# A change to a kernel

A Trainium2 kernel in raw Bass. Each change is traced through the code before it is run; then its result is given, and at the end why.

## The inputs

From the reference program:

~~~python
D_MODEL = 1024
BATCH = 1
SEQ = 512
DEPTH = 1
GRID_W = 64
CTX_LEN = 256
N_MOD = 6
NORM_EPS = 1e-6
FOURIER_GROUPS = 4
FOURIER_GROUP_DIM = 64
FOURIER_WIDTH = FOURIER_GROUPS * FOURIER_GROUP_DIM
DIFF_HEADS = 6
DIFF_HEAD_DIM = 64
DIFF_VALUE_DIM = 2 * DIFF_HEAD_DIM
DIFF_QK_WIDTH = DIFF_HEADS * 2 * DIFF_HEAD_DIM
DIFF_V_WIDTH = DIFF_HEADS * DIFF_VALUE_DIM
IN_WIDTH = FOURIER_WIDTH + 2 * DIFF_QK_WIDTH + DIFF_V_WIDTH
MIX_WIDTH = FOURIER_WIDTH + DIFF_V_WIDTH
QUERY_BLOCK = 128
ROPE_BASE = 10000.0
ROPE_AXIS_DIM = DIFF_HEAD_DIM // 2
N_EXPERTS = 64
TOP_K = 8
N_EXPERT_GROUPS = 8
TOP_K_GROUPS = 4
D_EXPERT = 256
ROUTED_SCALE = 2.5
EXPERT_BLOCK = 128
kernel_name = "hybrid_fourier_diffattn_moe_dit"
_drawn_inputs = setup_inputs
def setup_inputs(seed: int = 0) -> dict:
    key = jax.random.key(seed)
    ks = jax.random.split(key, 26)
    def nrm(k, shape, scale):
        return jax.random.normal(k, shape, jnp.float32) * scale
    def gain(k, shape):
        return 1.0 + 0.1 * jax.random.normal(k, shape, jnp.float32)
    d = D_MODEL
    return {
        "x": nrm(ks[0], (BATCH, SEQ, d), 1.0),
        "c": nrm(ks[1], (BATCH, d), 1.0),
        "ctx": nrm(ks[2], (BATCH, CTX_LEN, d), 1.0),
        "c_ctx": nrm(ks[3], (d,), 1.0),
        "w_mod": nrm(ks[4], (DEPTH, d, N_MOD * d), d ** -0.5),
        "b_mod": nrm(ks[5], (DEPTH, N_MOD * d), 0.02),
        "g_attn_pre": gain(ks[6], (DEPTH, d)),
        "g_attn_post": gain(ks[7], (DEPTH, d)),
        "w_in": nrm(ks[8], (DEPTH, d, IN_WIDTH), d ** -0.5),
        "w_fourier": nrm(ks[9], (DEPTH, FOURIER_GROUPS, FOURIER_GROUP_DIM, FOURIER_GROUP_DIM), FOURIER_GROUP_DIM ** -0.5),
        "lambda_q1": nrm(ks[10], (DEPTH, DIFF_HEAD_DIM), 0.1),
        "lambda_k1": nrm(ks[11], (DEPTH, DIFF_HEAD_DIM), 0.1),
        "lambda_q2": nrm(ks[12], (DEPTH, DIFF_HEAD_DIM), 0.1),
        "lambda_k2": nrm(ks[13], (DEPTH, DIFF_HEAD_DIM), 0.1),
        "g_subln": gain(ks[14], (DEPTH, DIFF_VALUE_DIM)),
        "w_out": nrm(ks[15], (DEPTH, MIX_WIDTH, d), MIX_WIDTH ** -0.5),
        "g_ffn_pre": gain(ks[16], (DEPTH, d)),
        "g_ffn_post": gain(ks[17], (DEPTH, d)),
        "w_router": nrm(ks[18], (DEPTH, d, N_EXPERTS), d ** -0.5),
        "router_bias": nrm(ks[19], (DEPTH, N_EXPERTS), 0.01),
        "w_gate": nrm(ks[20], (DEPTH, N_EXPERTS, d, D_EXPERT), d ** -0.5),
        "w_up": nrm(ks[21], (DEPTH, N_EXPERTS, d, D_EXPERT), d ** -0.5),
        "w_down": nrm(ks[22], (DEPTH, N_EXPERTS, D_EXPERT, d), D_EXPERT ** -0.5),
        "ws_gate": nrm(ks[23], (DEPTH, d, D_EXPERT), d ** -0.5),
        "ws_up": nrm(ks[24], (DEPTH, d, D_EXPERT), d ** -0.5),
        "ws_down": nrm(ks[25], (DEPTH, D_EXPERT, d), D_EXPERT ** -0.5),
    }
def setup_inputs(seed=0):
    import zlib
    import numpy as np
    out = dict(_drawn_inputs(seed))
    spreads = {}
    factors = {}
    for name, (base, spread) in spreads.items():
        noise = np.random.default_rng([zlib.crc32(name.encode()), seed]).standard_normal(out[name].shape)
        drawn = base * np.exp(spread * noise) if base else spread * noise
        out[name] = jnp.asarray(drawn.astype(out[name].dtype))
    for name, factor in factors.items():
        out[name] = (out[name] * factor).astype(out[name].dtype)
    return out
~~~

## The kernel

This version passes the check below. Parts that the changes do not touch are left out, as marked.

~~~python
import math
from contextlib import ExitStack
import concourse.bass as bass
from concourse import mybir
F32 = mybir.dt.float32
I32 = mybir.dt.int32
U32 = mybir.dt.uint32
ALU = mybir.AluOpType
ACT = mybir.ActivationFunctionType
AX = mybir.AxisListType.X
P = 128
D = 1024
KC = D // P
NLAT, NCTX = 512, 256
NT = NLAT // P
# ... lines 16 to 18 left out
HEADS, HD = 6, 64
VD = 2 * HD
QKW = HEADS * VD
NE, TOPK, NGRP, TOPG = 64, 8, 8, 4
# ... lines 23 to 28 left out
UNITS = HEADS * NT
U = 4
MAXOV = NLAT * TOPK // P - 1
TURNS = NE // U + MAXOV
SPAN, SPANS = 6, 8
assert SPAN * SPANS >= TURNS - 1
NB = (TURNS + 1) * U
SKIP = 100000.0
GU_W = KC * DE
WBUF = 3 * GU_W
# ... lines 39 to 41 left out
C_ID, C_TRI, C_IOTA, C_LT, C_V, C_CC, C_SC = 0, 128, 256, 448, 512, 544, 672
C_MAP = 800
C_ROW = 802
C_ALL = 803
def at(index, size):
    return slice(index, index + size) if isinstance(index, int) else bass.ds(index, size)
# ... lines 48 to 50 left out
def build(nc, A):
    ctx = ExitStack()
    sb = lambda name, shape, dt=F32: ctx.enter_context(nc.sbuf_tensor(name, shape, dt))
    sem = lambda name: ctx.enter_context(nc.semaphore(name))
    with ctx:
# ... lines 56 to 60 left out
        freg = sb("freg", [P, 2560])
        grow = sb("grow", [P, 2, D])
        const = sb("const", [P, C_ALL])
# ... lines 64 to 67 left out
        gain = sb("gain", [P, 4, KC])
        modc = sb("modc", [P, 6, KC, 2])
        scl1 = sb("scl1", [P, KC, 2])
        rowc = sb("rowc", [P, 4, KC])
# ... lines 72 to 77 left out
        take = sb("take", [P, U], I32)
        put = sb("put", [P, U, 4], I32)
        ps = ctx.enter_context(nc.psum_tensor("ps", [P, 8, 512], F32))
# ... lines 81 to 89 left out
        qreg = heap[:, 0:2 * WBUF]
# ... lines 91 to 98 left out
        gsum, rank, idxf, skf, wkf, pf, bf = (rt[:, 1792 + 32 * i:1824 + 32 * i] for i in range(7))
        slots = rt[:, 0:5 * NB].bitcast(I32).rearrange("p (b k) -> p b k", k=5)
        steer = rt[0:1, 1408:1408 + NB + 3].bitcast(I32)
        table = rt[:, 1024:1024 + 2 * NB]
# ... lines 103 to 126 left out
        iota = const[:, C_IOTA:C_IOTA + NB]
# ... lines 128 to 131 left out
        dve_step, pool_step = sem("dve_step"), sem("pool_step")
# ... lines 133 to 136 left out
        mod_done, mod_ready = sem("mod_done"), sem("mod_ready")
# ... lines 138 to 149 left out
        pv_done, o_copied, o_square, o_rms, o_normed = sem("pv_done"), sem("o_copied"), sem("o_square"), sem("o_rms"), sem("o_normed")
        ot_done, ot_out = sem("ot_done"), sem("ot_out")
        rowc_ready, row_done = sem("rowc_ready"), sem("row_done")
# ... lines 153 to 159 left out
        place_ready, places, table_copied, table_spread, xg_zero = (
            sem(n) for n in ("place_ready", "places", "table_copied", "table_spread", "xg_zero"))
        hot_ready, hot_used, slots_ready, steer_ready = sem("hot_ready"), sem("hot_used"), sem("slots_ready"), sem("steer_ready")
        sgu_done, s_gate, s_up, s_mid, smt_done, smt_out, sy_done, sy_out = (
            sem(n) for n in ("sgu_done", "s_gate", "s_up", "s_mid", "smt_done", "smt_out", "sy_done", "sy_out"))
        w_in = [sem(f"w_in{s}") for s in range(U)]
        take_ready, put_ready = sem("take_ready"), sem("put_ready")
# ... lines 167 to 190 left out
        def item_landed(eng, name):
            i = place[name]
            eng.wait_ge(item_in[i % NFRONT], 16 * (i // NFRONT + 1))
# ... lines 194 to 239 left out
        def proj_plan():
# ... lines 241 to 243 left out
            for i, (c, t) in enumerate(proj_units):
# ... lines 245 to 248 left out
                if rope:
# ... lines 250 to 276 left out
                    def pool_step_(e, c=c, width=width, slot=slot, n=n_rope):
# ... lines 278 to 280 left out
                        e.tensor_tensor(a, a, b, ALU.add).then_inc(rope_sum, 1)
# ... lines 282 to 326 left out
        def _(sp):
            col = lambda a: a.rearrange("(p c) -> p c", c=KC)
            sp.dma_start(colc[:, 0], col(A["c"][0])).then_inc(cond_in, 16)
            sp.dma_start(colc[:, 1], col(A["c_ctx"])).then_inc(cond_in, 16)
            sp.dma_start(const[:], A["consts"]).then_inc(const_in, 16)
            xl = A["x"][0].rearrange("(t p) n -> t p n", p=P)
            xc = A["ctx"][0].rearrange("(t p) n -> t p n", p=P)
            for t in range(NCT):
                sp.dma_start(xctx[:, t], xc[t]).then_inc(x_in[t], 16)
            for t in range(NT):
                sp.dma_start(xres[:, t], xl[t]).then_inc(x_in[NCT + t], 16)
            for i, (name, _, _) in enumerate(items):
                if i >= NFRONT:
                    _, used, count = items[i - NFRONT]
                    sp.wait_ge(used, count)
                for dst, src in source(name):
                    sp.dma_start(dst, src).then_inc(item_in[i % NFRONT], 16)
                if name == "shd":
                    break
            for t in range(NT):
                sp.wait_ge(h2_ready, t + 1)
                sp.dma_start(h2_dram[t * P:(t + 1) * P, :], h2[:, t % 2]).then_inc(h2_stored[t % 2], 16)
            def load_expert(s, e):
                v = gate_up(wbuf(s))
                sp.dma_start(v[:, 0], A["w_gate"][0, e].rearrange("(p c) n -> p c n", c=KC)).then_inc(w_in[s], 16)
                sp.dma_start(v[:, 1], A["w_up"][0, e].rearrange("(p c) n -> p c n", c=KC)).then_inc(w_in[s], 16)
# ... lines 353 to 363 stand in the diff
                with sp.If(q * SPAN + 1 < turns):
                    with sp.Fori(1, SPAN + 1) as i:
                        g = (q * SPAN + i).with_bounds(min_val=1, max_val=TURNS - 1)
                        with sp.If(g < turns):
                            for u in range(U):
                                code = [sp.value_load(steer[0:1, at(u * (NB // U) + g - i, 1)], min_val=0,
                                                      max_val=2 * (NE // U) - 1) for i in range(2)]
                                sp.wait_ge(dn_done, g * U + (u - U + 1))
                                with sp.If((code[0] >> 1) > (code[1] >> 1)):
                                    e = (code[0] >> 1).with_bounds(min_val=1, max_val=NE // U - 1) * U + u
                                    v = gate_up(wbuf(u))
                                    for k, name in enumerate(("w_gate", "w_up")):
                                        w = A[name][0].rearrange("e (p c) n -> p e (c n)", c=KC)
                                        sp.dma_start(v[:, k].rearrange("p c n -> p (c n)").unsqueeze(1),
                                                     w[:, bass.ds(e, 1)]).then_inc(w_in[u], 16)
                                    w = A["w_down"][0].rearrange("e (c p) n -> p e c n", c=2)
                                    sp.dma_start(down(wbuf(u)).unsqueeze(1), w[:, bass.ds(e, 1)]).then_inc(w_in[u], 16)
            sp.wait_ge(moe_done, 1)
            yv = y_dram.rearrange("(t p k) (h n) -> t h p k n", p=P, k=TOPK, h=2)
            for c in range(2 * NT):
                if c >= RBUFS:
                    sp.wait_ge(r_red, c - RBUFS + 1)
                sp.dma_start(ranks(c), yv[c // 2, c % 2]).then_inc(r_in[c], 16)
            for t in range(NT):
                for x in r_fin:
                    sp.wait_ge(x, t + 1)
                sp.dma_start(A["out"][0, t * P:(t + 1) * P, :], shy[:, t]).then_inc(stored, 16)
            sp.wait_ge(stored, 16 * NT)
            for s in h2_stored:
                sp.wait_ge(s, 16 * NT // 2)
        @block.scalar
        def _(act):
            col = lambda a: a.rearrange("(p c) -> p c", c=KC)
            small = [(bmod[:], A["b_mod"][0].rearrange("(m p c) -> p m c", m=6, c=KC)),
                     (gain[:, 0], col(A["g_attn_pre"][0])), (gain[:, 1], col(A["g_attn_post"][0])),
                     (gain[:, 2], col(A["g_ffn_pre"][0])), (gain[:, 3], col(A["g_ffn_post"][0])),
# ... lines 400 to 411 left out
            for t in range(NCT + NT):
                act.wait_ge(x_in[t], 16)
                src = xctx[:, t] if t < NCT else xres[:, t - NCT]
                act.activation(xn[:, t], src, ACT.Square, accum_out=nrm[:, 0, t:t + 1]).then_inc(squares, 1)
# ... lines 416 to 423 left out
            act.wait_ge(mod_ready, 3)
            for c in range(KC):
                act.wait_ge(hctx_raw, c + 1)
                act.activation(hT[:, c, 0:NCTX], hT[:, c, 0:NCTX], ACT.Identity,
                               bias=modc[:, 0, c, 1:2], scale=scl1[:, c, 1:2]).then_inc(hctx_ready, 1)
# ... lines 429 to 438 left out
            def exps(n, h, qt):
                need(act, at_done, n - 1)
                for m in range(2):
                    act.wait_ge(nmax[m], n + 1)
                    act.activation(prob[:, qt % 2, m], psf[:, 1024 * m:1024 * m + NTOK], ACT.Exp,
                                   bias=stat[:, qt, m:m + 1], accum_out=stat[:, qt, 2 + m:3 + m]).then_inc(exped[m], 1)
# ... lines 445 to 447 left out
            def square(n, qt):
                act.wait_ge(pv_done, n + 1)
                act.wait_ge(combined, n + 1)
                act.activation(osb[:, qt % 2], ps[:, 6, 0:VD], ACT.Copy, scale=stat[:, qt, 4:5]).then_inc(o_copied, 1)
                act.wait_ge(o_copied, n + 1)
                act.activation(junk, osb[:, qt % 2], ACT.Square, accum_out=stat[:, qt, 7:8]).then_inc(o_square, 1)
            def ot_evac(n, h, qt):
                act.wait_ge(ot_done, n + 1)
                act.activation(mixT[:, at((2 + h) * NLAT + qt * P, P)], ps[:, 7, 0:P], ACT.Copy,
                               scale=gsub[:, 1:2]).then_inc(ot_out, 1)
# ... lines 458 to 491 left out
            for t in range(NT):
# ... lines 493 to 498 left out
                act.activation(sq, xres[:, t], ACT.Square, accum_out=nrm[:, 0, 10 + t:11 + t]).then_inc(x1_square, 1)
# ... lines 500 to 577 left out
        def _(pe):
            mm = nc.tensor.matmul
            def modulation(m):
                item_landed(pe, f"mod{m}0")
                if m >= 2:
                    pe.wait_ge(mod_ready, m - 1 if m < 4 else m)
                w = [item(f"mod{m}{h}").rearrange("p (k n) -> p k n", k=4) for h in range(2)]
                for k in range(KC):
                    if k == 4:
                        item_landed(pe, f"mod{m}1")
                    for g in range(4):
                        last = mm(ps[32 * g:32 * g + 32, 6 + m % 2, 0:256], silc[:, k],
                                  w[k // 4][:, k % 4, 256 * g:256 * g + 256], start=(k == 0), stop=(k == KC - 1))
                last.then_inc(mod_done, 1)
# ... lines 592 to 625 left out
            for i, (c, t) in enumerate(proj_units):
# ... lines 627 to 630 left out
                for k in range(KC):
# ... lines 632 to 635 left out
                    last = mm(ps[:, i % 4], hT[:, k, t * P:(t + 1) * P], w[:, k], start=(k == 0), stop=(k == KC - 1))
                last.then_inc(proj_done, 1)
                if i == 0:
                    pe.wait_ge(wbd_in, 64)
                    for j in range(2):
                        for s in range(2):
                            last = mm(ps[:, 7, (2 * j + s) * P:(2 * j + s + 1) * P],
                                      const[:, (C_CC, C_SC)[s]:(C_CC, C_SC)[s] + P], wbd[:, j], start=True, stop=True)
# ... lines 644 to 648 left out
            pe.wait_ge(roped, sum(1 for s, _ in plan_proj["free"] if s is roped))
            pe.wait_ge(turn_out, n_turn)
            pe.wait_ge(bd_ready, 1)
            for t in range(NT):
                for j in range(2):
                    last = mm(ps[:, t, 256 * j:256 * j + 256], FT[:, j, t * P:(t + 1) * P],
                              bd[:, j].rearrange("p s n -> p (s n)"), start=True, stop=True)
                last.then_inc(g_done, 1)
            item_landed(pe, "dft")
            dft = item("dft").rearrange("p (s t n) -> p s t n", s=2, t=NT)
            pe.wait_ge(g_ready, NT)
            for j in range(2):
                for t in range(NT):
                    for s in range(2):
# ... lines 663 to 669 stand in the diff
                    pe.wait_ge(q_staged, n + 1)
                need(pe, exped[m], n)
                mm(ps[:, 2 * m], qz[:, qt % 2, m], kT[:, at(h * NTOK, 512)], start=True, stop=True)
                mm(ps[:, 2 * m + 1, 0:256], qz[:, qt % 2, m], kT[:, at(h * NTOK + 512, 256)],
                   start=True, stop=True).then_inc(s_done[m], 1)
            def values(n, h, qt):
                pe.wait_ge(at_out[0], n + 1)
                pe.wait_ge(at_out[1], n + 1)
                need(pe, o_copied, n)
                for k in range(NCT + NT):
                    last = mm(ps[:, 6, 0:VD], aT[:, qt % 2, k * P:(k + 1) * P], vt[:, k, at(h * VD, VD)],
# ... lines 681 to 690 left out
            def turn_out_rows(n, qt):
                pe.wait_ge(o_normed, n + 1)
                need(pe, ot_out, n)
                nc.tensor.transpose(ps[:, 7, 0:P], onrm[:, qt % 2], ident).then_inc(ot_done, 1)
            def pe_unit(h, u):
# ... lines 696 to 699 left out
                    turn_probs(n - 2, (u - 2) % 4)
                scores(n, h, u, 1)
                if not first or u >= 3:
                    values(n - 3, h - (1 if u < 3 else 0), (u - 3) % 4)
# ... lines 704 to 710 stand in the diff
                for u in range(NT):
                    pe_unit(h, u)
            turn_probs(UNITS - 2, 2)
            values(UNITS - 3, HEADS - 1, 1)
            turn_out_rows(UNITS - 4, 0)
            turn_probs(UNITS - 1, 3)
            values(UNITS - 2, HEADS - 1, 2)
            turn_out_rows(UNITS - 3, 1)
# ... lines 719 to 724 stand in the diff
                if i >= 2:
                    pe.wait_ge(row_out[half], i // 2)
                for c in range(4):
                    last = mm(ps[:, 4 + half, c * P:(c + 1) * P],
                              rowc[:, r, 4 * half + c:4 * half + c + 1].broadcast_to([P, P]), ident,
                              start=True, stop=True)
# ... lines 731 to 737 stand in the diff
                if t:
                    pe.wait_ge(h2t_act, t)
                    pe.wait_ge(h2t_dve, t)
                else:
# ... lines 742 to 744 left out
                    last = nc.tensor.transpose(ps[:, 4 + c // 4, (c % 4) * P:(c % 4 + 1) * P],
                                               h2[:, t % 2].rearrange("p (j c) -> p j c", c=KC)[:, :, c], ident)
                last.then_inc(h2t_done, 1)
            for t in range(NT):
# ... lines 749 to 754 stand in the diff
                last.then_inc(wo_done, 1)
                if t >= 2:
                    turn_h2(t - 2)
            turn_h2(NT - 2)
# ... lines 759 to 761 left out
            for t in range(NT):
                for k in range(KC):
                    last = mm(ps[:, 7, t * NE:(t + 1) * NE], hT2[:, k, t * P:(t + 1) * P], wrt[:, k],
# ... lines 765 to 767 left out
            item_landed(pe, "shd")
            gu = item("shgu").rearrange("p (w c n) -> p w c n", w=2, c=KC)
            dn = item("shd")[:, 0:GU_W].rearrange("p (c n) -> p c n", c=2)
            def shared_gu(t):
                pe.wait_ge(*((s_up, t - 1) if t >= 2 else (y_scaled, NT)))
                for k in range(KC):
                    last = mm(ps[:, t % 2], hT2[:, k, t * P:(t + 1) * P], gu[:, :, k], start=(k == 0), stop=(k == KC - 1))
                last.then_inc(sgu_done, 1)
            def shared_down(t):
                pe.wait_ge(s_mid, t + 1)
                if t:
                    pe.wait_ge(smt_out, t)
                v = hmid[:, t % 2].rearrange("p (j c) -> p j c", c=2)
                for c in range(2):
                    last = nc.tensor.transpose(ps[:, 6, c * P:(c + 1) * P], v[:, :, c], ident)
                last.then_inc(smt_done, 1)
                pe.wait_ge(smt_out, t + 1)
                if t:
                    pe.wait_ge(sy_out, t)
                for n in range(2):
                    for c in range(2):
                        last = mm(ps[:, 2 + n], hmT[:, t % 2, c], dn[:, c, n * 512:(n + 1) * 512],
                                  start=(c == 0), stop=(c == 1))
# ... lines 791 to 797 stand in the diff
                mm(ps[:, 4, t * NE:(t + 1) * NE], tri, mask[:, t], start=True, stop=(t == 0))
                for s in range(t):
                    mm(ps[:, 4, t * NE:(t + 1) * NE], ones[:], mask[:, s], start=False, stop=(s == t - 1))
            for t in range(NT):
# ... lines 802 to 811 stand in the diff
                ph, bvw = hot(t)
                for k in range(TOPK):
# ... lines 814 to 819 stand in the diff
                    mm(ps[64 * n:64 * n + 64, 4 + a, 0:2 * NB], ident[:, 64 * a:64 * a + 64], table,
                       start=True, stop=True)
            mm(ps[0:1, 6, 0:NB], const[:, C_MAP + 1:C_MAP + 2], table[:, 0:NB], start=True, stop=True)
            for u in range(U):
# ... lines 824 to 829 stand in the diff
                    last = nc.tensor.transpose(ps[:, 4 + c // 4, (c % 4) * P:(c % 4 + 1) * P],
                                               xg[:, s].rearrange("p (j c) -> p j c", c=KC)[:, :, c], ident)
                last.then_inc(xt_done, 1)
            def pe_block(g, u):
                b = g * U + u
                first = isinstance(g, int) and b == 0
                code = pe.value_load(steer[0:1, at(u * (NB // U) + g, 1)], min_val=0, max_val=2 * (NE // U) - 1)
                if not first:
                    before = pe.value_load(steer[0:1, code_before(g, u)], min_val=0, max_val=2 * (NE // U) - 1)
                pe.wait_ge(w_in[u], 48 + 48 * (code >> 1))
# ... lines 840 to 843 left out
                def gate_up_half(a):
                    for k in range(KC):
                        for f in range(2):
                            last = mm(halves(u % 2)[64 * f:64 * f + 64, a], xgT[:, u % 2, k, 64 * a:64 * a + 64],
                                      gu[:, :, k, P * f:P * f + P], start=(k == 0), stop=(k == KC - 1))
                    return last
                with pe.If((code & 1) > 0):
# ... lines 851 to 857 left out
            def code_before(g, u):
                return at((u - 1) % U * (NB // U) + (g if u else g - 1), 1)
# ... lines 860 to 880 left out
            def pe_ending(g):
                code = pe.value_load(steer[0:1, code_before(g, 0)], min_val=0, max_val=2 * (NE // U) - 1)
# ... lines 883 to 885 left out
            pe.wait_ge(slots_ready, 1)
# ... lines 887 to 901 left out
        def _(dve):
            steps = [0]
            def link(ins):
                steps[0] += 1
                ins.then_inc(dve_step, 1)
                dve.wait_ge(dve_step, steps[0])
# ... lines 908 to 910 left out
            for t in range(NCT + NT):
# ... lines 912 to 914 left out
                dve.tensor_scalar(xn[:, t], src, nrm[:, 2, t:t + 1], None, ALU.mult).then_inc(xn_ready, 1)
# ... lines 916 to 918 left out
            def modulation_out(m):
                dve.wait_ge(mod_done, m + 1)
                rows, cols = grow[:, 0, 0:256], grow[:, 0, 256:512]
                link(dve.tensor_copy(rows.rearrange("p (c j) -> p c j", c=KC),
                                     ps[:, 6 + m % 2, 0:256].rearrange("p (j c) -> p c j", c=KC)))
                link(dve.transpose(cols, rows))
                dve.tensor_tensor(modc[:, m], cols.rearrange("p (c s) -> p c s", c=KC)[:, :, 0:2],
                                  bmod[:, m].unsqueeze(2).broadcast_to([P, KC, 2]), ALU.add).then_inc(mod_ready, 1)
                dve.wait_ge(mod_ready, m + 1 if m < 2 else m + 2)
            dve.wait_ge(small_in, 16 * NSMALL)
            modulation_out(0)
            modulation_out(1)
            dve.wait_ge(mod_ready, 2)
            dve.scalar_tensor_tensor(scl1[:], modc[:, 1], 1.0, gain[:, 0].unsqueeze(2).broadcast_to([P, KC, 2]),
                                     ALU.add, ALU.mult).then_inc(mod_ready, 1)
            dve.wait_ge(mod_ready, 3)
            for c in range(KC):
                dve.wait_ge(hlat_raw, c + 1)
                dve.tensor_scalar(hT[:, c, NCTX:], hT[:, c, NCTX:], scl1[:, c, 0:1], modc[:, 0, c, 0:1],
                                  ALU.mult, ALU.add).then_inc(hlat_ready, 1)
            dve.wait_ge(late_in, 16 * NLATE)
            for i in range(2):
                last = dve.tensor_tensor_reduce(out=junk[:, i * HD:(i + 1) * HD], in0=lamv[:, 2 * i], in1=lamv[:, 2 * i + 1],
                                                scale=1.0, scalar=0.0, op0=ALU.mult, op1=ALU.add,
                                                accum_out=lam[:, i:i + 1])
# ... lines 944 to 947 left out
            dve.scalar_tensor_tensor(lam[:, 4:5], lam[:, 3:4], -LAM0, lam[:, 2:3], ALU.add, ALU.subtract)
            dve.tensor_scalar(gsub[:, 1:2], gsub[:, 0:1], 1.0 - LAM0, None, ALU.mult).then_inc(setup, 1)
            for step in plan_proj["dve"]:
                step(dve)
# ... lines 952 to 964 stand in the diff
                dve.wait_ge(dve_step, att0 + k + 1 + n * N_LINK)
            att0 = steps[0]
            def at_evac(n, qt):
                dve.wait_ge(at_done, n + 1)
                dve.tensor_copy(aT[:, qt % 2, 512:768], ps[:, 5, 0:256]).then_inc(at_out[1], 1)
            def dve_unit(h, u):
# ... lines 971 to 982 left out
                alink(dve.scalar_tensor_tensor(st[:, 6:7], st[:, 2:3], lam[:, 4:5], st[:, 5:6], ALU.mult, ALU.mult), n, 1)
                dve.scalar_tensor_tensor(prob[:, u % 2, 0], prob[:, u % 2, 1], st[:, 6:7], prob[:, u % 2, 0],
                                         ALU.mult, ALU.add).then_inc(combined, 1)
# ... lines 986 to 988 left out
            with dve.Fori(1, HEADS) as h:
                for u in range(NT):
                    dve_unit(h, u)
# ... lines 992 to 997 stand in the diff
                dve.tensor_copy(row_dst.rearrange("p (j c) -> p c j", c=KC)[:, 4:8],
                                ps[:, 5].rearrange("p (c j) -> p c j", c=4)).then_inc(row_out[1], 1)
            for half in range(2):
# ... lines 1001 to 1005 left out
            for t in range(NT):
# ... lines 1007 to 1010 left out
                dve.scalar_tensor_tensor(tmp1, psf[:, b * 512:b * 512 + D], nrm[:, 2, 6 + t:7 + t], grow[:, 0],
                                         ALU.mult, ALU.mult).then_inc(y_scaled, 1)
                dve.wait_ge(y_scaled, t + 1)
                dve.tensor_tensor(xres[:, t], xres[:, t], tmp1, ALU.add).then_inc(x1_ready, 1)
# ... lines 1015 to 1018 left out
                dve.scalar_tensor_tensor(h2[:, t % 2], xres[:, t], nrm[:, 2, 10 + t:11 + t], srow[:, 0],
                                         ALU.mult, ALU.mult).then_inc(h_scaled, 1)
# ... lines 1021 to 1026 left out
            sel, selm, selr, wn, sslot = (rt[:, 512 + 256 * i:768 + 256 * i] for i in range(5))
            t4 = lambda v: v.rearrange("p (t e) -> p t e", t=NT)
            t48 = lambda v: v.rearrange("p (t g e) -> p t g e", t=NT, g=NGRP)
            m8 = qreg[:, WBUF:WBUF + 256].rearrange("p (t g k) -> p t g k", t=NT, g=NGRP)
            cmp1, cmp2 = qreg[:, WBUF + 256:WBUF + 512], qreg[:, WBUF + 512:WBUF + 768]
            v8, idx = qreg[:, WBUF + 768:WBUF + 800], qreg[:, WBUF + 800:WBUF + 832].bitcast(U32)
# ... lines 1033 to 1042 left out
            link(dve.tensor_tensor(t4(sel), t4(sc), rbias[:].unsqueeze(1).broadcast_to([P, NT, NE]), ALU.add))
            for t in range(NT):
                for g in range(NGRP):
                    last = dve.max(out=m8[:, t, g], in_=sel[:, t * NE + g * GE:t * NE + (g + 1) * GE])
            link(last)
            g3 = gsum.rearrange("p (t g) -> p t g", t=NT)
            link(dve.tensor_tensor(g3, m8[:, :, :, 0], m8[:, :, :, 1], ALU.add))
# ... lines 1050 to 1052 left out
            link(dve.tensor_tensor(t48(cmp2), other, own, ALU.is_equal))
            earlier = const[:, C_LT:C_LT + 64].unsqueeze(1).broadcast_to([P, NT, 64])
            link(dve.tensor_tensor(t4(cmp2), t4(cmp2), earlier, ALU.mult))
            link(dve.tensor_tensor(cmp1, cmp1, cmp2, ALU.add))
            link(dve.tensor_reduce(rank, cmp1.rearrange("p (g k) -> p g k", k=NGRP), AX, ALU.add))
            link(dve.tensor_scalar(rank, rank, float(TOPG), -1e30, ALU.is_ge, ALU.mult))
            link(dve.tensor_tensor(selm.rearrange("p (g e) -> p g e", e=GE), sel.rearrange("p (g e) -> p g e", e=GE),
                                   rank.unsqueeze(2).broadcast_to([P, NT * NGRP, GE]), ALU.add))
            for t in range(NT):
                last = dve.max(out=v8[:, 8 * t:8 * t + 8], in_=selm[:, t * NE:(t + 1) * NE])
            link(last)
            for t in range(NT):
                dve.max_index(idx[:, 8 * t:8 * t + 8], v8[:, 8 * t:8 * t + 8], selm[:, t * NE:(t + 1) * NE])
            for t in range(NT):
                last = dve.match_replace(selr[:, t * NE:(t + 1) * NE], v8[:, 8 * t:8 * t + 8],
                                         selm[:, t * NE:(t + 1) * NE], -3e38)
            link(last)
            dve.tensor_tensor(mask, selm, selr, ALU.not_equal).then_inc(mask_ready, 1)
            dve.tensor_copy(idxf, idx)
            dve.wait_ge(mask_ready, 1)
            link(dve.tensor_tensor(selr, sc, mask, ALU.mult))
            link(dve.tensor_reduce(small[:, 0:4], t4(selr), AX, ALU.add))
            link(dve.tensor_scalar(small[:, 4:8], small[:, 0:4], 1e-20, None, ALU.add))
# ... lines 1076 to 1081 stand in the diff
            link(dve.scalar_tensor_tensor(nb, ps[:, 5, 0:NE], float(3 * P), nb, ALU.is_gt, ALU.add))
            lane = lambda v, u: v.rearrange("p (j u) -> p u j", u=U)[:, u]
            for u in range(U):
                last = dve.tensor_tensor_scan(lane(bend, u), ones[:, 0:NE // U], lane(nb, u), 0.0, ALU.mult, ALU.add)
            link(last)
            link(dve.tensor_tensor(base, bend, nb, ALU.subtract))
# ... lines 1088 to 1102 stand in the diff
            dve.tensor_scalar(ints[:, 96:128], ints[:, 0:32], 8, 256 - U, ALU.logical_shift_right, ALU.bitwise_and)
            link(dve.tensor_scalar(ints[:, 64:96], ints[:, 0:32], 5, 7 * U, ALU.logical_shift_right, ALU.bitwise_and))
            link(dve.tensor_tensor(intl, intl, ints[:, 96:128], ALU.bitwise_or))
            dve.tensor_copy(pf, ints[:, 32:64])
            dve.tensor_tensor(bf, intl, ints[:, 64:96], ALU.add).then_inc(place_ready, 1)
            dve.wait_ge(place_ready, 1)
            for t in range(NT):
                if t >= 2:
                    dve.wait_ge(hot_used, t - 1)
# ... lines 1112 to 1114 left out
                for k in range(TOPK):
                    i = t * TOPK + k
                    dve.tensor_scalar(bvw[:, k, 0:NB], iota[:, 0:NB], bf[:, i:i + 1], const[:, C_V + i:C_V + i + 1],
                                      ALU.is_equal, ALU.mult)
                    last = dve.tensor_scalar(bvw[:, k, NB:2 * NB], iota[:, 0:NB], bf[:, i:i + 1], wkf[:, i:i + 1],
                                             ALU.is_equal, ALU.mult)
                last.then_inc(hot_ready, 1)
            link(dve.tensor_scalar(cmp3, bend, const[:, C_ROW:C_ROW + 1], None, ALU.is_le))
            link(dve.tensor_reduce(small[:, 32:32 + U], cmp3.rearrange("p (j u) -> p u j", u=U), AX, ALU.add))
            link(dve.tensor_reduce(small[0:1, 43:44], bend[0:1, NE - U:NE], AX, ALU.max))
            dve.tensor_scalar(small[0:1, 40:41], small[0:1, 43:44], -1.0, None, ALU.add)
# ... lines 1126 to 1131 stand in the diff
            emp, rowf = freg[:, 512:512 + NB], freg[:, 704:704 + NB]
            emp2, rowf2 = (freg[:, 896 + 384 * i:896 + 384 * i + 2 * NB].rearrange("p (a n) -> p a n", a=2) for i in range(2))
            link(dve.tensor_scalar(emp, table[:, 0:NB], 0.0, SKIP, ALU.is_equal, ALU.mult))
# ... lines 1135 to 1141 stand in the diff
            link(dve.tensor_scalar(e2, ps[0:1, 6, NB:2 * NB], float(NE // U - 1), 2.0, ALU.min, ALU.mult))
            by_lane = lambda v: v.rearrange("p (u t) -> p u t", u=U)
            dve.scalar_tensor_tensor(by_lane(steer[:, 0:NB]), ps[0:1, 6, 0:NB].rearrange("p (t u) -> p u t", u=U), 0.0,
                                     by_lane(e2), ALU.is_gt, ALU.add).then_inc(steer_ready, 1)
            dve.tensor_copy(slots.bitcast(F32)[:, :, 3:5].rearrange("p b a -> p a b"), tw)
            link(dve.tensor_scalar(emp2, tv, 0.0, SKIP, ALU.is_equal, ALU.mult))
            link(dve.scalar_tensor_tensor(rowf2, tv, 2.0, emp2, ALU.mult, ALU.add))
# ... lines 1149 to 1160 stand in the diff
            def dve_block(g, u):
                b = g * U + u
                first = isinstance(g, int) and b == 0
                take_tokens(b + 2, (u + 2) % U)
# ... lines 1165 to 1167 left out
                dve.tensor_tensor(two(hmid[:, u % 2]), halves(u % 2)[:, :, 1], two(gsil[:, u % 2]), ALU.mult)\
# ... lines 1169 to 1172 left out
            def y_evac(g, u):
                dve.wait_ge(dn_done, g * U + u)
                need(dve, y_out[(u - 1) % 2], done_scatters(g, u))
                dve.wait_ge(put_ready, g * U + u)
# ... lines 1177 to 1184 stand in the diff
            dve.wait_ge(steer_ready, 1)
            turns = dve.value_load(steer[0:1, NB:NB + 1], min_val=0, max_val=TURNS - 1) + 1
            with dve.Fori(0, SPANS) as q:
                with dve.If(q * SPAN + 1 < turns):
                    with dve.Fori(1, SPAN + 1) as i:
                        g = (q * SPAN + i).with_bounds(min_val=1, max_val=TURNS - 1)
                        with dve.If(g < turns):
# ... lines 1192 to 1194 left out
            def gate_half(t):
                dve.wait_ge(r_rms, t + 1)
                link(dve.scalar_tensor_tensor(dve_part(shy, t), dve_part(shy, t), nrm[:, 2, 14 + t:15 + t],
                                              dve_part(grow, 1), ALU.mult, ALU.mult))
                dve.tensor_tensor(dve_part(shy, t), dve_part(shy, t), dve_part(xres, t), ALU.add).then_inc(r_fin[1], 1)
            for c in range(2 * NT):
# ... lines 1201 to 1203 left out
                dve.tensor_reduce(rsum(c), ranks(c).rearrange("p k n -> p n k"), AX, ALU.add).then_inc(r_red, 1)
# ... lines 1205 to 1208 left out
        def _(pool):
            steps = [0]
            def link(ins):
                steps[0] += 1
                ins.then_inc(pool_step, 1)
                pool.wait_ge(pool_step, steps[0])
            link(pool.memset(mhalf[:], -0.5))
            def rms(i, ready):
                link(pool.tensor_scalar(nrm[:, 1, i:i + 1], nrm[:, 0, i:i + 1], 1.0 / D, EPS, ALU.mult, ALU.add))
# ... lines 1218 to 1256 left out
            o_rms_(UNITS - 3, 1)
            o_rms_(UNITS - 2, 2)
            o_rms_(UNITS - 1, 3)
            steps[0] += UNITS
            for t in range(NT):
# ... lines 1262 to 1266 left out
                pool.tensor_tensor(h2[:, t % 2], h2[:, t % 2], srow[:, 1], ALU.add).then_inc(h2_ready, 1)
            for t in range(NT):
# ... lines 1269 to 1272 left out
                pool.tensor_tensor(hmid[:, t % 2], gsil[:, t % 2], sreg[:, 1024 + (t % 2) * DE:1024 + (t % 2) * DE + DE],
                                   ALU.mult).then_inc(s_mid, 1)
# ... lines 1275 to 1278 left out
            for t in range(NT):
                if t >= 2:
                    pool.wait_ge(hot_used, t - 1)
                ph, _ = hot(t)
                for k in range(TOPK):
                    last = pool.tensor_scalar(ph[:, k], iota[:, 0:P], pf[:, t * TOPK + k:t * TOPK + k + 1], None, ALU.is_equal)
                last.then_inc(places, 1)
            def code_of(g, lane):
                return pool.value_load(steer[0:1, at(lane * (NB // U) + g, 1)], min_val=0, max_val=2 * (NE // U) - 1)
            def gather(b, u, code):
                pool.wait_ge(take_ready, b + 1)
                pool.sem_inc(pool_tick, 1)
# ... lines 1291 to 1300 stand in the diff
                ahead = code_of(g + (u + 2) // U, (u + 2) % U)
                if not first:
                    before = code_of(g if u else g - 1, (u - 1) % U)
                pool.wait_ge(xt_done, b + 1)
                gather(b + 2, u + 2, ahead)
                if not first:
                    scatter(b, u, before)
            def scatter(b, u, code):
# ... lines 1309 to 1312 left out
                rows = lambda a, n: pool.indirect_dma_start(
# ... lines 1314 to 1316 left out
                    bounds_check=2 * NLAT * TOPK - 1, oob_is_err=False).then_inc(y_out[(u - 1) % 2], 16)
                rows(0, P)
                with pool.If((code & 1) > 0):
                    rows(1, P)
                with pool.If((code & 1) < 1):
# ... lines 1322 to 1331 stand in the diff
            turns = pool.value_load(steer[0:1, NB:NB + 1], min_val=0, max_val=TURNS - 1) + 1
            with pool.Fori(0, SPANS) as q:
                with pool.If(q * SPAN + 1 < turns):
                    with pool.Fori(1, SPAN + 1) as i:
                        g = (q * SPAN + i).with_bounds(min_val=1, max_val=TURNS - 1)
                        with pool.If(g < turns):
                            for u in range(U):
                                pool_block(g, u)
            scatter(turns * U, 0, code_of(turns - 1, U - 1))
            counts = [pool.value_load(steer[0:1, NB + 1 + i:NB + 2 + i], min_val=0, max_val=16 * U * TURNS)
# ... lines 1342 to 1345 left out
            for t in range(NT):
                for h in range(2):
                    pool.wait_ge(r_red, 2 * t + h + 1)
                    pool.tensor_tensor(part(t, h), part(t, h), rsum(2 * t + h), ALU.add).then_inc(r_sum, 1)
# ... lines 1350 to 1352 left out
                pool.tensor_tensor(pool_part(shy, t), pool_part(shy, t), pool_part(grow, 1), ALU.mult).then_inc(r_gated, 1)
                pool.wait_ge(r_gated, t + 1)
                pool.tensor_tensor(pool_part(shy, t), pool_part(shy, t), pool_part(xres, t), ALU.add)\
                    .then_inc(r_fin[0], 1)
_OUT = ((1, NLAT, D), "float32")
def shape_tables():
# ... lines 1359 to 1363 left out
    c[:, C_IOTA:C_IOTA + NB] = np.arange(NB)
# ... lines 1365 to 1400 left out
~~~

## The check

Each version is built for the chip and then run in the instruction-level simulator with its race detector on. The run must end, and the outputs must be finite and agree with the reference within bounds. A version can fail by a data race, a semaphore race, a deadlock, NaN or inf, wrong values, a read of memory that it has not written, or a refusal by the build. The simulator fills memory that was never written with NaN and refuses most reads of bytes that still belong to an earlier tile. The race detector takes semaphore waits and drains, with what follows from them, as order. Queue order serves between TensorE's matmuls and transposes, except in the row-tile case below; on another engine it does not order a compute instruction's write after an earlier compute instruction's read, whatever the distance. It also counts as data races, when nothing orders them, two engines on one PSUM bank and 32-partition quadrant, reads included; two matmuls from different row tiles of one tiling mode into one bank and quadrant; and two Pool instructions in which different Q7 cores both read or both write the same 16 partitions, the cores being counted from each operand's start partition. A wait on an engine's compute instruction covers its earlier compute instructions. Most reads of SBUF or PSUM bytes last written under another tensor's name are refused, padding included.

## Change 1, to the kernel above

~~~diff
--- before.py
+++ after.py
@@ -353,11 +353,11 @@
                 sp.dma_start(down(wbuf(s)), A["w_down"][0, e].rearrange("(c p) n -> p c n", c=2)).then_inc(w_in[s], 16)
             load_expert(0, 0)
             load_expert(1, 1)
+            sp.wait_ge(hot_used, NT)
+            load_expert(2, 2)
             sp.wait_ge(sgu_done, NT)
             sp.wait_ge(sy_done, NT)
             load_expert(3, 3)
-            sp.wait_ge(hot_used, NT)
-            load_expert(2, 2)
             sp.wait_ge(steer_ready, 1)
             turns = sp.value_load(steer[0:1, NB:NB + 1], min_val=0, max_val=TURNS - 1) + 1
             with sp.Fori(0, SPANS) as q:
@@ -663,7 +663,7 @@
                         last = mm(ps[:, 4 + j], fg[:, t, j, s], dft[:, s, t], start=(t == 0 and s == 0),
                                   stop=(t == NT - 1 and s == 1))
                 last.then_inc(fmix_done, 1)
-            for m in range(2, 6):
+            for m in range(2, 4):
                 modulation(m)
             def scores(n, h, qt, m):
                 if m == 0:
@@ -704,7 +704,7 @@
                 if not first:
                     turn_out_rows(n - 4, u)
             pe.wait_ge(fmix_ready, 2)
-            pe.wait_ge(mod_ready, 7)
+            pe.wait_ge(mod_ready, 5)
             for u in range(NT):
                 pe_unit(0, u)
             with pe.Fori(1, HEADS) as h:
@@ -719,6 +719,10 @@
             values(UNITS - 1, HEADS - 1, 3)
             turn_out_rows(UNITS - 2, 2)
             turn_out_rows(UNITS - 1, 3)
+            pe.wait_ge(o_copied, UNITS)
+            modulation(4)
+            pe.wait_ge(ot_out, UNITS)
+            modulation(5)
             pe.wait_ge(rowc_ready, 1)
             for i in range(8):
                 r, half = i // 2, i % 2
@@ -731,7 +735,6 @@
                 last.then_inc(row_done, 1)
             pe.wait_ge(ot_out, UNITS)
             item_landed(pe, "wo0")
-            item_landed(pe, "wo1")
             w = [item(f"wo{n}").rearrange("p (c n) -> p c n", c=MIXC) for n in range(2)]
             def turn_h2(t):
                 pe.wait_ge(h2_ready, t + 1)
@@ -749,6 +752,8 @@
                 if t >= 2:
                     pe.wait_ge(y_scaled, t - 1)
                 for n in range(2):
+                    if t == 0 and n == 1:
+                        item_landed(pe, "wo1")
                     for c in range(MIXC):
                         last = mm(ps[:, 2 * (t % 2) + n], mixTv[:, c, t * P:(t + 1) * P], w[n][:, c],
                                   start=(c == 0), stop=(c == MIXC - 1))
@@ -791,7 +796,6 @@
                 last.then_inc(sy_done, 1)
             shared_gu(0)
             shared_gu(1)
-            shared_down(0)
             pe.wait_ge(mask_ready, 1)
             mask = rt[:, 256:512].rearrange("p (t e) -> p t e", t=NT)
             for t in range(NT):
@@ -802,10 +806,9 @@
                 last = mm(ps[:, 5, 0:NE], ones[:], mask[:, t], start=(t == 0), stop=(t == NT - 1))
             last.then_inc(pos_done, 1)
             shared_gu(2)
+            shared_gu(3)
+            shared_down(0)
             shared_down(1)
-            shared_gu(3)
-            shared_down(2)
-            shared_down(3)
             for t in range(NT):
                 pe.wait_ge(hot_ready, t + 1)
                 pe.wait_ge(places, t + 1)
@@ -814,6 +817,7 @@
                     last = mm(ps[:, 7, 0:2 * NB], ph[:, k], bvw[:, k], start=(t == 0 and k == 0),
                               stop=(t == NT - 1 and k == TOPK - 1))
                 last.then_inc(hot_used, 1)
+            shared_down(2)
             pe.wait_ge(table_copied, 1)
             for a in range(2):
                 for n in range(2):
@@ -824,6 +828,7 @@
                 last = mm(ps[0:1, 6, NB + u * (NB // U):NB + (u + 1) * (NB // U)], freg[:, 224 + u:225 + u],
                           ident[:, 0:NB // U], start=True, stop=True)
             last.then_inc(table_spread, 1)
+            shared_down(3)
             def turn_x(n, s, k):
                 pe.wait_ge(xg_in[s], 16 * (k + 1))
                 for c in range(KC):
@@ -952,13 +957,8 @@
             for t in range(1, NT, 2):
                 dve.wait_ge(g_done, t + 1)
                 dve.tensor_copy(fg[:, t].rearrange("p j s n -> p (j s n)"), ps[:, t]).then_inc(g_ready, 1)
-            for m in range(2, 6):
+            for m in range(2, 4):
                 modulation_out(m)
-            dve.wait_ge(mod_ready, 7)
-            dve.tensor_tensor(rowc[:, 0], modc[:, 2, :, 0], gain[:, 1], ALU.mult)
-            dve.scalar_tensor_tensor(rowc[:, 1], modc[:, 4, :, 0], 1.0, gain[:, 2], ALU.add, ALU.mult)
-            dve.tensor_copy(rowc[:, 2], modc[:, 3, :, 0])
-            dve.tensor_tensor(rowc[:, 3], modc[:, 5, :, 0], gain[:, 3], ALU.mult).then_inc(rowc_ready, 1)
             N_LINK = 2
             def alink(ins, n, k):
                 ins.then_inc(dve_step, 1)
@@ -992,6 +992,13 @@
             steps[0] += N_LINK * UNITS
             at_evac(UNITS - 2, 2)
             at_evac(UNITS - 1, 3)
+            for m in range(4, 6):
+                modulation_out(m)
+            dve.wait_ge(mod_ready, 7)
+            dve.tensor_tensor(rowc[:, 0], modc[:, 2, :, 0], gain[:, 1], ALU.mult)
+            dve.scalar_tensor_tensor(rowc[:, 1], modc[:, 4, :, 0], 1.0, gain[:, 2], ALU.add, ALU.mult)
+            dve.tensor_copy(rowc[:, 2], modc[:, 3, :, 0])
+            dve.tensor_tensor(rowc[:, 3], modc[:, 5, :, 0], gain[:, 3], ALU.mult).then_inc(rowc_ready, 1)
             for i in range(1, 8, 2):
                 dve.wait_ge(row_done, i + 1)
                 row_dst = (grow[:, 0], srow[:, 0], srow[:, 1], grow[:, 1])[i // 2]
@@ -1076,6 +1083,15 @@
             link(dve.reciprocal(small[:, 8:12], small[:, 4:8]))
             link(dve.tensor_scalar(small[:, 12:16], small[:, 8:12], ROUTED_SCALE, None, ALU.mult))
             link(dve.tensor_tensor(t4(wn), t4(selr), small[:, 12:16].unsqueeze(2).broadcast_to([P, NT, NE]), ALU.mult))
+            pick = qreg[:, WBUF + 1024:WBUF + 1024 + 2 * NT * TOPK * NE].rearrange("p (i e) -> p i e", e=NE)
+            def pick_chosen(table_, out, j):
+                for i in range(NT * TOPK):
+                    t = i // TOPK
+                    last = dve.scalar_tensor_tensor(pick[:, 2 * i + j], iota[:, 0:NE], idxf[:, i:i + 1],
+                                                    table_[:, t * NE:(t + 1) * NE], ALU.is_equal, ALU.mult,
+                                                    accum_out=out[:, i:i + 1])
+                link(last)
+            pick_chosen(wn, wkf, 1)
             dve.wait_ge(pos_done, 1)
             link(dve.tensor_scalar(nb, ps[:, 5, 0:NE], float(P), 1.0, ALU.is_gt, ALU.add))
             link(dve.scalar_tensor_tensor(nb, ps[:, 5, 0:NE], float(2 * P), nb, ALU.is_gt, ALU.add))
@@ -1088,15 +1104,7 @@
             pos = ps[:, 4, 0:256]
             link(dve.scalar_tensor_tensor(t4(sslot), base.unsqueeze(1).broadcast_to([P, NT, NE]), 1024.0, t4(pos),
                                           ALU.mult, ALU.add))
-            pick = qreg[:, WBUF + 1024:WBUF + 1024 + 2 * NT * TOPK * NE].rearrange("p (i e) -> p i e", e=NE)
-            for t in range(NT):
-                for k in range(TOPK):
-                    i = t * TOPK + k
-                    for j, (table_, out) in enumerate(((sslot, skf), (wn, wkf))):
-                        last = dve.scalar_tensor_tensor(pick[:, 2 * i + j], iota[:, 0:NE], idxf[:, i:i + 1],
-                                                        table_[:, t * NE:(t + 1) * NE], ALU.is_equal, ALU.mult,
-                                                        accum_out=out[:, i:i + 1])
-            link(last)
+            pick_chosen(sslot, skf, 0)
             link(dve.tensor_copy(ints[:, 0:32], skf))
             dve.tensor_scalar(ints[:, 32:64], ints[:, 0:32], P - 1, None, ALU.bitwise_and)
             dve.tensor_scalar(intl, idx.bitcast(I32), U - 1, None, ALU.bitwise_and)
@@ -1126,6 +1134,9 @@
             dve.tensor_scalar(small[0:1, 41:42], small[0:1, 43:44], 32.0 * U // 2, None, ALU.mult)
             link(dve.tensor_scalar(small[0:1, 42:43], small[0:1, 43:44], 16.0 * U // 2, 16.0, ALU.mult, ALU.add))
             link(dve.tensor_copy(steer[:, NB:NB + 3], small[0:1, 40:43]))
+            slots_flat = slots.rearrange("p b k -> p (b k)")
+            def take_tokens(b, u):
+                dve.tensor_copy(take[:, u:u + 1], slots_flat[:, at(b * 5, 1)]).then_inc(take_ready, 1)
             dve.wait_ge(hot_used, NT)
             dve.tensor_copy(table, ps[:, 7, 0:2 * NB]).then_inc(table_copied, 1)
             dve.wait_ge(table_copied, 1)
@@ -1135,7 +1146,9 @@
             link(dve.scalar_tensor_tensor(rowf, table[:, 0:NB], -1.0, emp, ALU.add, ALU.add))
             rowi = freg[:, 1664:1664 + NB].bitcast(I32)
             link(dve.tensor_copy(rowi, rowf))
-            dve.tensor_scalar(slots[:, :, 0], rowi, 3, None, ALU.logical_shift_right)
+            link(dve.tensor_scalar(slots[:, :, 0], rowi, 3, None, ALU.logical_shift_right))
+            take_tokens(0, 0)
+            take_tokens(1, 1)
             dve.wait_ge(table_spread, 1)
             tv, tw = ps[:, 4:6, 0:NB], ps[:, 4:6, NB:2 * NB]
             e2 = freg[0:1, 1856:1856 + NB]
@@ -1149,12 +1162,9 @@
             dve.tensor_scalar(slots[:, :, 1:3].rearrange("p b a -> p a b"), rowf2, const[:, C_MAP + 1:C_MAP + 2], -2.0,
                               ALU.add, ALU.add).then_inc(slots_ready, 1)
             dve.wait_ge(slots_ready, 1)
-            def take_tokens(b, u):
-                dve.tensor_copy(take[:, u:u + 1], slots_flat[:, at(b * 5, 1)]).then_inc(take_ready, 1)
             def take_rows(g, u):
                 need(dve, y_out[u % 2], g * (32 * U // 2) + 32 * ((u - 4) // 2 + 1))
                 dve.tensor_copy(put[:, u], slots_flat[:, at((g * U + u) * 5 + 1, 4)]).then_inc(put_ready, 1)
-            slots_flat = slots.rearrange("p b k -> p (b k)")
             def x_evac(n, s):
                 dve.wait_ge(xt_done, n + 1)
                 dve.tensor_copy(xgT[:, s, 4:8], ps[:, 5].rearrange("p (c n) -> p c n", c=4)).then_inc(xt_dve, 1)
@@ -1177,8 +1187,6 @@
                 w = put[:, (u - 1) % U, 3:4].bitcast(F32)
                 dve.tensor_scalar(yb[:, (u - 1) % 2, 512:1024], ps[:, 3], w, None, ALU.mult).then_inc(y_dve, 1)
             dve.wait_ge(sy_out, NT)
-            take_tokens(0, 0)
-            take_tokens(1, 1)
             x_evac(0, 0)
             for u in range(U):
                 dve_block(0, u)
@@ -1291,10 +1299,13 @@
                 rows = lambda n: pool.indirect_dma_start(
                     xg[0:n, u % 2], None, h2_dram[:], bass.IndirectOffsetOnAxis(take[0:n, u % U:u % U + 1], 0),
                     bounds_check=NLAT - 1, oob_is_err=False).then_inc(xg_in[u % 2], 16)
-                with pool.If((code & 1) > 0):
+                if code is None:
                     rows(P)
-                with pool.If((code & 1) < 1):
-                    rows(P // 2)
+                else:
+                    with pool.If((code & 1) > 0):
+                        rows(P)
+                    with pool.If((code & 1) < 1):
+                        rows(P // 2)
             def pool_block(g, u):
                 b = g * U + u
                 first = isinstance(g, int) and b == 0
@@ -1322,10 +1333,9 @@
                     rows(1, 2)
             for s in h2_stored:
                 pool.wait_ge(s, 16 * NT // 2)
+            gather(0, 0, None)
+            gather(1, 1, None)
             pool.wait_ge(steer_ready, 1)
-            pool.wait_ge(slots_ready, 1)
-            gather(0, 0, code_of(0, 0))
-            gather(1, 1, code_of(0, 1))
             for u in range(U):
                 pool_block(0, u)
             pool.wait_ge(steer_ready, 1)
~~~

### Trace

1. Diff inventory.
- SP: `load_expert(2, 2)` behind `hot_used` moves ahead of the `sgu_done`/`sy_done` waits and `load_expert(3, 3)`.
- PE: `modulation(4)` and `modulation(5)` (banks 6 and 7) move behind attention, with waits on `o_copied` and `ot_out`. The attention gate drops from `mod_ready` 7 to 5.
- PE: the `wo1` landing wait moves to t=0, n=1.
- PE: the `shared_down` calls (banks 6, 2, 3) move. 0 and 1 follow `shared_gu(3)`, 2 follows the hot matmuls, 3 follows `table_spread`.
- DVE: modulation outputs 4 and 5 and `rowc` move behind attention. `pick_chosen` splits the picks. `take_tokens` 0 and 1 move before the `table_spread` wait.
- Pool: the first two gathers use P rows without a code, and the `slots_ready` wait goes.

2. SP order. Does `load_expert(2, 2)` now block something the PE needs for `hot_used` = 4? The hot loop needs `hot_ready`, `places` and the items up to `shd`, all of which SP issued earlier. Afterwards SP needs `sgu_done` 4 and `sy_done` 4, the latter raised by `shared_down(3)`. That call's printed waits are `s_mid`, `smt_out`, `sy_out`, none waiting for an expert weight. No cycle appears in the printed lines.

3. Modulation counts. The outputs give `mod_ready` 1, 2, then 3 for `scl1`, 4 for m=2, 5 for m=3, 6 and 7 for m=4 and 5. `modulation(4)` waits for 4, so bank 6 has been copied out by m=2's output. `modulation(5)` waits for 5, covering m=3's bank 7. Attention used both banks in between: bank 6 is read with `o_copied`, now awaited at UNITS = 24, and bank 7 with `ot_out`, also awaited at 24. `rowc_ready` follows `mod_ready` 7, and the row matmuls wait for it.

4. DVE step counts. `att0 = steps[0]` is taken after four modulation outputs instead of six, so the attention waits shift with it. After attention `steps[0] += N_LINK * UNITS` adds 48, then the moved `link` calls continue. The scratch `grow[:, 0, 0:512]` is consumed before the `row_out` copies fill `grow`, since those follow `row_done`. The step counter stays consistent.

5. Item ring. Do the items after `mod51` hold up attention? SP refills a slot after `mod_done` 5 or 6, now late. The PE's next printed item demands are `wo0` and `wo1`, after both modulations. The list itself is left out; the printed PE order is consistent with it. The `wo1` wait precedes the first n=1 matmul at t=0, so later trips are covered.

6. Shared expert order. `shared_gu(2)` waits `s_up` 1 and `shared_gu(3)` waits `s_up` 2, which free banks 0 and 1 and need no `shared_down`. Pool's fourth `s_mid` precedes its `places`; its hmid slot 1 is freed by `shared_down(1)`, which precedes the hot loop. The ACT order of gates and evacuations is left out, so a cycle through it cannot be read from the print.

7. Picks. `wn` occupies rt[1280:1536], `sslot` rt[1536:1792]. `pick_chosen(wn, wkf, 1)` follows the link on `wn`. `idxf` was written by `dve.tensor_copy(idxf, idx)`, and later linked instructions cover it. The two calls write odd and even rows of `pick`. Each `accum_out` column is distinct, and `link(last)` closes both before use. The values are unchanged.

8. Early take and gather. `slots[:, :, 0]` is now linked before `take_tokens(0, 0)`. `slots_flat` is a view of the same tensor. Pool's `gather(0, 0, None)` waits `take_ready` 1 and follows `h2_stored`. With `None` it issues one P-row DMA, +16 on `xg_in[u % 2]`, the same total as either branch. Scatter reads `put`, which DVE writes after `slots_ready`. Does the PE now overwrite banks 4 and 5 before DVE reads `tv` and `tw`? `turn_x` runs only behind `pe.wait_ge(slots_ready, 1)`, after DVE's last read of them.

9. `shared_down(2)`. Its transposes write bank 6, columns 0 to 255, after `smt_out` 2. The call itself then waits `smt_out` 3, so the bank is free before the table matmuls enter it. The hot sums sit in bank 7 and are untouched by banks 6, 2 and 3. This placement holds.

10. `shared_down(3)`. NB first: MAXOV = 4096/128 − 1 = 31, TURNS = 16 + 31 = 47, NB = 48 × 4 = 192. The PE fills `ps[0:1, 6, 0:NB]`, columns 0 to 191, and `ps[0:1, 6, NB...]`, columns 192 to 383, then raises `table_spread`. DVE waits for that and reads `ps[0:1, 6, NB:2 * NB]` into `e2`, then `ps[0:1, 6, 0:NB]` into `steer`. Meanwhile the PE goes directly to `shared_down(3)`, which transposes into `ps[:, 6, c * P:(c + 1) * P]`, columns 0 to 255, partition 0 included.

11. Does any wait order those? `pe.wait_ge(s_mid, 4)` concerns Pool's product, which precedes `places` and was already implied by the hot loop. `pe.wait_ge(smt_out, 3)` was already met inside `shared_down(2)`. Both hold before `table_spread` is raised, so neither can imply DVE reads that start after it. `steer_ready` and `slots_ready` are the signals after the reads, and the PE's `slots_ready` wait stands later, past `shared_down(3)`. Formerly all four `shared_down` calls preceded the table matmuls, so nothing followed into bank 6 before that wait.

12. Consequence. The transposes overwrite columns 0 to 191 and part of 192 to 383, the very bytes DVE reads, in quadrant 0. The Trainium skill's PSUM page says TensorE writing and VectorE reading one bank and quadrant at once is a collision, and asks for a semaphore by bank and quadrant. A wrong `steer` could also spoil the `code` values, but that follows from the unordered pair.

13. Weighing. The moved modulations, picks and early gathers close on printed lines. The write in `shared_down(3)` against DVE's bank 6 reads has no ordering on any schedule. A deadlock through the unseen ACT order is only possible. The forecast is a data race on PSUM bank 6.

Verdict before the run: it fails with a data race (chance of passing: 4 in 100).

### Result

The version failed with a data race.

~~~text
PsumBankConflict: PSUM bank conflict (core 0): DVE READ(ps) and the earlier PE WRITE(ps) both use PSUM bank 6, partitions 0-31, and nothing orders them: the earlier instruction is PE instruction #1219 and engine DVE is only synchronized with PE instructions through #1217.
Prior Instruction I-2285 :  PE Matmult out=[dt.float32@ps_set+3200:[[4096, 128], [1, 128]]] in=[dt.float32@const_set:[[803, 128], [1, 128]], dt.float32@sreg_set+2305:[[3072, 128], [2, 128]]] start_tensor_calc=True stop_tensor_calc=True is_transpose=True tile_size=(128, 128) tile_position=(0, 0)  update:S[smt_done]++1
Current Instruction I-3879 : DVE TensorScalarPtr wait:S[table_spread]>=1 out=[dt.float32@freg_set+1856:[[2560, 1], [1, 192]]] in=[dt.float32@ps_set+3264:[[4096, 1], [1, 192]], 15, 2] op0=AluOpType.min reverse0=False op1=AluOpType.mult reverse1=False apply_transpose=False is_tensor_scalar_addr=False is_scalar_tensor_tensor=False is_tensor_tensor_scan=False negate_second_output=False  update:S[dve_step]++1
~~~

## Trying a fix

Step 10 found this fault: the PE Matmult at ps+3200 is the second transpose (c = 1) of `shared_down(3)`, bank 6 columns 128 to 255. The DVE `e2` read at ps+3264 starts at column 192. The repair tried here orders both bank 6 reads, `e2` and `steer`, before that call; `steer_ready` is raised by the later one.

~~~diff
--- before.py
+++ after.py
@@ -829,4 +829,5 @@
                           ident[:, 0:NB // U], start=True, stop=True)
             last.then_inc(table_spread, 1)
+            pe.wait_ge(steer_ready, 1)
             shared_down(3)
             def turn_x(n, s, k):
~~~

The wait puts both DVE reads of bank 6 before the transposes, and the DVE needs only `table_spread` from the PE to reach `steer_ready`. Its `sy_out` wait stands later, so no printed cycle arises. The count of 1 matches the one printed increment. The remaining risk is an overlap in left-out buffer layouts, exposed by the early gathers or by `load_expert(2, 2)` running beside the late shared calls. That is possible but less likely than a pass. Chance of passing: 82 in 100.

The patched version passed the check.

The run bears out the missing order and shows no second fault or deadlock in the simulator; the patched version was not run on a chip. The wait cures the fault. The forecast's "needs only `table_spread` from the PE" omits `hot_used` and `pos_done`, both raised earlier.

## Why change 1 failed

The deciding rule is in the check's description and the Trainium skill's PSUM page: two engines on one bank and quadrant need order. Before the change every `shared_down` preceded the table matmuls, and `pe.wait_ge(slots_ready, 1)` held back later work. A chip would be exposed to a collision error and wrong steering values; not run.

The trace in hindsight. The forecast before the first run was right. Steps 10 and 11 decided it, and both hold. The counts for `mod_ready` and NB recount correctly. Step 5 rested on the left-out item list and step 6 left the ACT order open. The patched version keeps the same moved calls and passes, so neither deadlocks in the simulator.

To carry over. When PE work that writes a PSUM bank and quadrant is moved past matmuls whose result another engine reads from the same bank and quadrant, check that a wait which implies the end of the last such read stands before the moved write, even where the columns differ.
